# A change to a kernel

A Trainium2 kernel in raw Bass. Each change is traced through the code before it is run; then its result is given, and at the end why.

## The inputs

From the reference program:

~~~python
D_MODEL = 1024
BATCH = 1
SEQ = 512
DEPTH = 1
HEAD_DIM = D_MODEL // 16
RET_HEADS = 8
NSA_HEADS = 8
NSA_KV_GROUPS = 2
HEADS_PER_GROUP = NSA_HEADS // NSA_KV_GROUPS
RET_WIDTH = RET_HEADS * HEAD_DIM
NSA_WIDTH = NSA_HEADS * HEAD_DIM
MIX_WIDTH = RET_WIDTH + NSA_WIDTH
KV_WIDTH = NSA_KV_GROUPS * HEAD_DIM
RET_CHUNK = 128
RET_ROPE_BASE = 10000.0
NSA_ROPE_BASE = 500000.0
ROPE_DIM = HEAD_DIM // 4
CMP_BLOCK = 32
CMP_STRIDE = 16
CMP_HIDDEN = 256
SLC_BLOCK = 64
SLC_TOPK = 16
WINDOW = 512
NSA_QBLK = 64
NEG = -1e30
BIG = 1e9
EPS = 1e-6
SPLITS = (RET_WIDTH, RET_WIDTH, RET_WIDTH, RET_WIDTH, NSA_WIDTH, 6 * KV_WIDTH, 3 * NSA_HEADS, NSA_WIDTH)
PROJ_WIDTH = sum(SPLITS)
MLA_HEADS = 8
QK_NOPE = 64
QK_ROPE = 32
QK_HEAD = QK_NOPE + QK_ROPE
V_HEAD = 64
Q_LORA = 256
KV_LORA = 128
ROPE_THETA = 10000.0
Q_BLOCK = 128
RWKV_HEADS = 8
RWKV_HEAD = 64
RWKV_DIM = RWKV_HEADS * RWKV_HEAD
DECAY_LORA = 64
AAA_LORA = 64
GATE_LORA = 128
GN_EPS = 64e-5
PEER_HEADS = 8
TOPK = 16
def setup_inputs(seed=0):
    out = dict(first_inputs(seed))
    for name, value in second_inputs(seed + 1).items():
        if name != "x":
            out[name + "_2"] = value
    return out
def setup_inputs(seed=0):
    import zlib
    import numpy as np
    out = dict(_drawn_inputs(seed))
    spreads = {}
    factors = {'g_post': 3.475,
     'cmp_pe_k': 8.0,
     'cmp_w1_k': 3.345,
     'cmp_w2_k': 3.394,
     'cmp_pe_v': 8.0,
     'norm_mix_2': 5.172,
     'q_a_norm_2': 64.0,
     'w_uq_2': 19.383,
     'kv_a_norm_2': 64.0,
     'q_norm_2': 64.0,
     'k_norm_2': 64.0,
     'w_decay_up_2': 64.0,
     'w_aaa_up_2': 3.54,
     'aaa_base_2': 5.076,
     'k_k_2': 64.0,
     'k_a_2': 7.406,
     'r_k_2': 4.053,
     'ln_x_w_2': 64.0,
     'ln_x_b_2': 200.0,
     'norm_ffn_2': 37.6,
     'w_ukv_2': 4.844,
     'w_o_mla_2': 4.837,
     'decay_base_2': 8.0,
     'w_query_2': 8.0,
     'sub_keys1_2': 8.0,
     'sub_keys2_2': 8.0,
     'expert_down_2': 8.0,
     'expert_up_2': 8.0}
    for name, (base, spread) in spreads.items():
        noise = np.random.default_rng([zlib.crc32(name.encode()), seed]).standard_normal(out[name].shape)
        drawn = base * np.exp(spread * noise) if base else spread * noise
        out[name] = __import__('jax').numpy.asarray(drawn.astype(out[name].dtype))
    for name, factor in factors.items():
        out[name] = (out[name] * factor).astype(out[name].dtype)
    return out
~~~

## The kernel

This version passes the check below. Parts that the changes do not touch are left out, as marked.

~~~python
from contextlib import ExitStack
from dataclasses import dataclass
import numpy as np
import concourse.bass as bass
from concourse import mybir
F32 = mybir.dt.float32
F32R = mybir.dt.float32r
BF16 = mybir.dt.bfloat16
I32 = mybir.dt.int32
U32 = mybir.dt.uint32
ALU = mybir.AluOpType
ACT = mybir.ActivationFunctionType
AXX = mybir.AxisListType.X
ADD, SUB, MUL, MAX, MIN, EQ, POW = (ALU.add, ALU.subtract, ALU.mult, ALU.max, ALU.min, ALU.is_equal, ALU.pow)
P = 128
NT = 4
D = 1024
NJ = 8
# ... lines 19 to 76 left out
    def then_inc(self, sem, n):
        return self
# ... lines 79 to 84 left out
    def up(self, *key):
        self.n += self.step
        self.values[key] = self.n
        return self.sem, self.step
# ... lines 89 to 92 left out
    def now(self):
        return (self, self.n)
# ... lines 95 to 100 left out
    def wait_ge(self, *values):
        for v in values:
            if v is None:
                continue
            s, n = v
            n = s.total if n is None else n
            if self.e is not None and self.seen.get(id(s), 0) < n:
                self.seen[id(s)] = n
                self.e.wait_ge(s.sem, n)
# ... lines 110 to 113 left out
class Slots:
    every = []
    def __init__(self, views, order=None, turns=None):
        self.views, self.order, self.turns, self.of, self.back = views, order, turns, {}, {}
        if order is not None:
            self.of = {k: i % len(views) for i, k in enumerate(order)}
            self.before = {k: order[i - len(views)] for i, k in enumerate(order) if i >= len(views)}
        Slots.every.append(self)
        self.reset()
    def reset(self):
        self.n, self.held, self.used = 0, {}, set()
    def take(self, *key, at=None):
        if self.order is not None:
            prev = self.before.get(key)
        else:
            if at is None:
                at = self.turns[self.n] if self.turns else self.n % len(self.views)
                self.n += 1
            assert key not in self.used, key
            self.used.add(key)
            self.of[key] = at
            prev = self.held.get(at)
            self.held[at] = key
        if prev is None:
            return ()
        return self.back.get(prev, ()) if Eng.counting else self.back[prev]
    def __call__(self, *key):
        return self.views[self.of.get(key, 0) if Eng.counting else self.of[key]]
    def give(self, key, *values):
        self.back[key] = values
class Space:
    def __init__(self, ap, base, size):
        self.ap, self.at, self.end = ap, base, base + size
    def get(self, *shape):
        n = int(np.prod(shape))
        assert self.at + n <= self.end, (self.at, n, self.end)
        v = self.ap[:, self.at:self.at + n]
        self.at += n
        if len(shape) == 1:
            return v
        names = "abcd"[:len(shape)]
        return v.rearrange(f"p ({' '.join(names)}) -> p {' '.join(names)}",
                           **{names[k]: shape[k] for k in range(len(shape))})
# ... lines 157 to 162 left out
def ts(E, out_, a, s1, s2, op0, op1=None):
    if not E.e:
        return SKIP
    return E.e.tensor_scalar(out_, a, s1, s2, op0, op1) if op1 is not None else E.e.tensor_scalar(out_, a, s1, None, op0)
# ... lines 167 to 170 left out
def act(E, out_, a, f, **kw):
    return E.e.activation(out_, a, f, **kw) if E.e else SKIP
def cps(E, out_, a):
    return E.e.activation(out_, a, ACT.Copy) if E.e else SKIP
# ... lines 175 to 180 left out
def mm(E, out_, l, r, start, stop):
    return E.e.matmul(out_, l, r, start=start, stop=stop) if E.e else SKIP
def dma(E, out_, in_):
    return E.e.dma_start(out_, in_) if E.e else SKIP
# ... lines 185 to 191 left out
    for _ in range(n):
        next(stream, None)
def drain(stream):
    for _ in stream:
# ... lines 196 to 205 left out
def build(nc, A, out):
    Sig.every.clear()
    Slots.every.clear()
    ctx = ExitStack()
    with ctx:
        T, V, S, G, Q = [Eng() for _ in range(5)]
# ... lines 212 to 216 left out
        def arrival(name):
            return Sig(ctx.enter_context(nc.semaphore(name)), 16)
# ... lines 219 to 227 left out
        NCST = sum(CST.values())
# ... lines 229 to 234 left out
        with nc.sbuf_tensor("low", [P, nlow], F32) as low, nc.sbuf_tensor("high", [P, nph], F32) as high:
# ... lines 236 to 239 left out
        root = Space(low[:, :], 0, nlow)
        cst = root.get(NCST)
        C = {}
        o = 0
        for k, n in CST.items():
            C[k] = cst[:, o:o + n]
            o += n
        ident = C["ident"]
        nhalf = C["nhalf"]
        identb = root.get(64).bitcast(BF16)
        cmaskb = root.get(64).bitcast(BF16)
        hT = root.get(NJ, 512)
        gt1_2 = root.get(D)
        gt2_2 = root.get(D)
        colm = root.get(64)
# ... lines 255 to 261 stand in the diff
        assert root.at == nlow
        hTl = rview(hT_at, NJ, 512)
        wlo = [rview(wslot_at + 4096 * i, 4096) for i in range(NW)]
        hTh = rview(hi_at, NJ, 512)
        whi = [rview(hi_at + 4096 * (i + 1), 4096) for i in range(2)]
        banks = [ctx.enter_context(nc.psum_tensor(f"ps{i}", [P, 512], F32))[:, :] for i in range(8)]
        ps, po = Slots(banks[0:6]), Slots(banks[6:8])
        def jn(ap, n=512):
            return ap[:, 0:NJ * n].rearrange("p (j n) -> p j n", j=NJ)
        def rows8(src):
            return src.rearrange("(j p) n -> p j n", p=P)
        def q_weights(key, *pairs, at=None):
            Q.wait_ge(*W.take(*key, at=at))
            k = W.of[key]
            for view, src in pairs:
                dma(Q, view(W.views[k]), src).then_inc(*dw[k].up(*key))
        def loaded(*key):
            return dw[W.of[key]](*key) if key in W.of else None
        def cosr(k):
            return trig[:, k, 0, :]
        def sinr(k):
            return trig[:, k, 1, :]
# ... lines 284 to 290 stand in the diff
        pos = phase.get(16)
        G1 = phase.get(D)
        tmp0 = phase.rest()
        xt0 = tmp0.get(NT, D)
        ang, kk_, rr_ = [tmp0.get(9, 32) for _ in range(3)]
        nsat = tmp0.get(5, 16)
# ... lines 297 to 302 stand in the diff
        MOD += [("row", "w_ada", 2, 0, half, G1) for half in range(2)]
        MOD += [("col", "w_ada_2", w, 1, half, base) for w, base in ((0, 16), (1, 24), (3, 32), (4, 40)) for half in range(2)]
        MOD += [("row", "w_ada_2", w, 1, half, dst) for w, dst in ((2, gt1_2), (5, gt2_2)) for half in range(2)]
# ... lines 306 to 320 stand in the diff
                    ts(V, acc, w[:, j, :], c, None, MUL).then_inc(*dvem.up("sum", m, j))
# ... lines 322 to 334 stand in the diff
                i = mm(T, b, ones, acc, True, True)
            i.then_inc(*pem.up("close", m))
# ... lines 337 to 351 stand in the diff
            tt(V, sh, sh, bcol[:, bat:bat + 8], ADD).then_inc(*dve.up("sh", key))
            tt(V, sc, sc, bcol[:, bat + 8:bat + 16], ADD).then_inc(*dve.up("sc", key))
            V.wait_ge(dve("sc", key))
            stt(V, sc, sc, 1.0, gp, ADD, MUL).then_inc(*dve.up("cols", key))
        def s_norm(t, x, xh, ss, sa, sg, *ready):
            S.wait_ge(*ready)
            act(S, xh[:, t, :], x[:, t, :], ACT.Square, accum_out=ss[:, t:t + 1]).then_inc(*sa.up("sq", t))
            if t % 2 == 0:
                S.wait_ge(sg("rms", t), sa("sq", t))
                act(S, xh[:, t, :], x[:, t, :], ACT.Copy, scale=ss[:, 4 + t:5 + t]).then_inc(*sa.up("xh", t))
        def v_norm(t, x, xh, ss, sa, sv, sg):
            r = ss[:, 4 + t:5 + t]
            V.wait_ge(sa("sq", t))
            ts(V, r, ss[:, t:t + 1], 1.0 / D, 1e-6, MUL, ADD).then_inc(*sv.up("ms", t))
            if t % 2:
                V.wait_ge(sg("rms", t))
                ts(V, xh[:, t, :], x[:, t, :], r, None, MUL).then_inc(*sv.up("xh", t))
# ... lines 369 to 372 left out
        def pe_hT(xh, st, sp, sa, sv):
            T.wait_ge(*[(sv if t % 2 else sa)("xh", t) for t in range(NT)], d_cst.end())
            for j in range(NJ):
                T.wait_ge(*ps.take("hT", st, j))
                b = ps("hT", st, j)
                for t in range(NT):
                    i = tr(T, b[:, t * P:(t + 1) * P], xh[:, t, j * P:(j + 1) * P], ident)
                i.then_inc(*sp.up("hT", j))
        def s_hT(st, base, sp, sa, cols):
            for j in range(1, NJ, 2):
                S.wait_ge(sp("hT", j), cols)
                act(S, hT[:, j, :], ps("hT", st, j), ACT.Identity, scale=colm[:, base + 8 + j:base + 9 + j],
                    bias=colm[:, base + j:base + j + 1]).then_inc(*sa.up("hT", j))
                ps.give(("hT", st, j), sa.now())
        def v_hT(st, base, sp, sv, cols):
            for j in range(0, NJ, 2):
                V.wait_ge(sp("hT", j), cols)
                ts(V, hT[:, j, :], ps("hT", st, j), colm[:, base + 8 + j:base + 9 + j], colm[:, base + j:base + j + 1],
                   MUL, ADD).then_inc(*sv.up("hT", j))
                ps.give(("hT", st, j), sv.now())
        def sp_start():
            dma(Q, cst, A["cst"]).then_inc(*d_cst.up())
            for dst, src in ((ct[:, 0:8], "c"), (ct[:, 8:16], "c_2"), (b1c, "b_ada_c"), (gp1, "g_pre"),
                             (b2c, "b_ada_2_c"), (gp2, "norm_mix_2"), (gp3, "norm_ffn_2")):
                dma(Q, dst, A[src]).then_inc(*d_cols.up())
            dma(Q, posi[:, 0:9].bitcast(I32), A["pos"]).then_inc(*d_pos.up())
# ... lines 399 to 407 stand in the diff
            for w in range(2):
                S.wait_ge(dve0("angle", w))
# ... lines 410 to 416 stand in the diff
                g_norm(t, ss0, dve0, pool0)
            meet(G, "start")
        def dve_start():
            V.wait_ge(d_cst.end())
            cp(V, identb, ident).then_inc(*dve0.up("identb"))
            cp(V, cmaskb, C["caus"]).then_inc(*dve0.up("cmaskb"))
            V.wait_ge(act0("tanh"))
# ... lines 424 to 429 stand in the diff
            inv = C["inv"]
            tt(V, ang[:, 0:4, :], bx(pos[:, 0:4], 2, (P, 4, 32)), bx(inv[:, 0:32], 1, (P, 4, 32)), MUL).then_inc(*dve0.up())
            p4 = pos[:, 4:5]
            tt(V, ang[:, 4, 0:8], p4.to_broadcast([P, 8]), inv[:, 32:40], MUL).then_inc(*dve0.up())
            tt(V, ang[:, 4, 8:16], p4.to_broadcast([P, 8]), inv[:, 32:40], MUL).then_inc(*dve0.up())
            tt(V, ang[:, 4, 16:32], p4.to_broadcast([P, 16]), inv[:, 40:56], MUL).then_inc(*dve0.up())
            tt(V, ang[:, 5:9, 0:16], bx(pos[:, 5:9], 2, (P, 4, 16)), bx(inv[:, 40:56], 1, (P, 4, 16)), MUL).then_inc(*dve0.up())
            tt(V, ang[:, 5:9, 16:24], bx(pos[:, 0:4], 2, (P, 4, 8)), bx(inv[:, 32:40], 1, (P, 4, 8)), MUL).then_inc(*dve0.up())
            tt(V, ang[:, 5:9, 24:32], bx(pos[:, 0:4], 2, (P, 4, 8)), bx(inv[:, 32:40], 1, (P, 4, 8)), MUL).then_inc(*dve0.up())
            pi2 = 2 * np.pi
            m1 = 6.28125
# ... lines 441 to 443 left out
            for w, shift in ((0, 0.25), (1, 0.0)):
                if w:
                    V.wait_ge(act0("sin", 0))
                V.wait_ge(dve0.now())
                ts(V, kk_, ang, float(np.float32(1 / pi2)), shift, MUL, ADD).then_inc(*dve0.up())
                V.wait_ge(dve0.now())
                ts(V, kk_, kk_, big, None, ADD).then_inc(*dve0.up())
                V.wait_ge(dve0.now())
                ts(V, kk_, kk_, big, None, SUB).then_inc(*dve0.up())
                V.wait_ge(dve0.now())
                stt(V, rr_, kk_, -m1, ang, MUL, ADD).then_inc(*dve0.up())
                V.wait_ge(dve0.now())
                stt(V, rr_, kk_, -m2, rr_, MUL, ADD).then_inc(*dve0.up())
                V.wait_ge(dve0.now())
                stt(V, rr_, kk_, -m3, rr_, MUL, ADD).then_inc(*dve0.up())
                V.wait_ge(dve0.now())
                if shift:
                    ts(V, rr_, rr_, float(np.pi / 2), None, ADD).then_inc(*dve0.up())
                    V.wait_ge(dve0.now())
                lim = float(np.float32(3.1415925))
                ts(V, rr_, rr_, lim, -lim, MIN, MAX).then_inc(*dve0.up("angle", w))
            for t in range(NT):
# ... lines 466 to 479 stand in the diff
            PIECES[i], PIECES[i + 1] = PIECES[i + 1], PIECES[i]
        def pe_mod_side():
            for kind, m in PIECES:
                if kind == "c":
                    pe_mod_close(m)
                yield
        def dve_mod_side():
            for kind, m in PIECES:
                if kind == "a":
                    v_mod_sum(m, range(0, 4))
                elif kind == "b":
                    v_mod_sum(m, range(4, 8))
                else:
                    v_mod_close(m)
# ... lines 494 to 500 left out
        d_c1, d_cw = arrival("c1"), arrival("cmpw")
        ph = phase.rest()
        ph.end -= 1152
        c1 = ph.get(sum(C1.values()))
# ... lines 505 to 511 left out
        mix = ph.get(NT, D)
# ... lines 513 to 532 left out
        tmps = Slots([tmpb[:, i, :] for i in range(3)],
                     [(w, t) for w in ("rq", "rk", "sg1", "nq") for t in range(NT)] +
                     [(w, t) for t in range(NT) for w in ("ks", "kw")] + [("sg2", 0), ("sg2", 1), ("kc", 0), ("sg2", 2), ("sg2", 3)])
        rots = Slots([rotb[:, i, :] for i in range(2)], [(w, t) for w in ("rq", "nq") for t in range(NT)])
        PROJ1 = {"rq": (0, 512), "rk": (512, 512), "rv": (1024, 512), "sg1": (1536, 512), "nq": (2048, 512),
                 "kva": (2560, 512), "kvb": (3072, 280), "sg2": (3352, 512)}
        def tok(t):
            return slice(t * P, (t + 1) * P)
        def turned(key):
            return {"rq": rqT, "rk": rkT, "nq": nqT}[key]
        def pe_proj(w, t):
            n = PROJ1[w][1]
            T.wait_ge(loaded("p1", w), *ps.take(w, t))
            wv, b = jn(W("p1", w), n), ps(w, t)
            for j in range(NJ):
                i = mm(T, b[:, 0:n], hT[:, j, tok(t)], wv[:, j, :], j == 0, j == NJ - 1)
            i.then_inc(*pe1.up("proj", w, t))
            if t == NT - 1:
                W.give(("p1", w), pe1.now())
        def pe_turn(w, t, src, *ready):
            T.wait_ge(*ready, *ps.take("turn", w, t))
            b = ps("turn", w, t)
            for p in range(4):
                i = tr(T, b[:, p * P:(p + 1) * P], src[:, p * P:(p + 1) * P], ident)
            i.then_inc(*pe1.up("turn", w, t))
        def s_turn(w, t):
            S.wait_ge(pe1("turn", w, t))
            cps(S, turned(w)[:, :, tok(t)], v4(ps("turn", w, t))).then_inc(*act1.up("turn", w, t))
            ps.give(("turn", w, t), act1.now())
        def v_rope(w, t):
            s, u = halves(ps(w, t), H, 64), h3(tmps(w, t))
            dst = h3(rots("rq", t) if w == "rq" else rk[:, t, :])
            c_, s_ = bx(cosr(t), 1, (P, H, 32)), bx(sinr(t), 1, (P, H, 32))
            V.wait_ge(pe1("proj", w, t), act0("sin", 1), *tmps.take(w, t))
            if w == "rq":
                V.wait_ge(*rots.take("rq", t))
# ... lines 569 to 573 left out
        def g_rope(w, t):
            u = h3(tmps(w, t))
            dst = h3(rots("rq", t) if w == "rq" else rk[:, t, :])
# ... lines 577 to 580 left out
        def g_rope_part(sg, tm, key, x, n, half, cosa, sina, *ready, parts=P):
# ... lines 582 to 584 left out
            G.wait_ge(*ready, act0("sin", 1), *tm.take(*key))
# ... lines 586 to 593 left out
        def s_silu(w, t):
            S.wait_ge(pe1("proj", w, t), *tmps.take(w, t))
            act(S, tmps(w, t), ps(w, t), ACT.Tanh, scale=0.5).then_inc(*act1.up("tanh", w, t))
# ... lines 597 to 601 left out
        def pe_ret(t):
            for e in range(2):
                T.wait_ge(act1("turn", "rq", t), act1("turn", "rk", t), *ps.take("rs", t, e))
                rows, b = slice(64 * e, 64 * e + 64), ps("rs", t, e)
# ... lines 606 to 625 left out
        def v_ret(t):
# ... lines 627 to 660 left out
            ts(V, st[:, 0:8], st[:, 0:8], -1.0 / 64, None, MUL).then_inc(*dve1.up())
# ... lines 662 to 666 left out
            ts(V, st[:, 8:16], st[:, 8:16], 4.0 / 64, 4e-5, MUL, ADD).then_inc(*dve1.up("ms", t))
# ... lines 668 to 699 left out
        def s_kv(t):
# ... lines 701 to 704 left out
            for kind in range(3):
                src = a[:, kind * 128:(kind + 1) * 128].rearrange("p (g d) -> p g d", g=2)
                cps(S, kv_kind(kind), bx(src, 2, (P, 2, 2, 64))).then_inc(*act1.up())
            cps(S, vs[:, 0, t, :], a[:, 384:512]).then_inc(*act1.up())
            ps.give(("kva", t), act1.now())
            S.wait_ge(pe1("proj", "kvb", t))
            src = b[:, 0:128].rearrange("p (g d) -> p g d", g=2)
            cps(S, kv_kind(3), bx(src, 2, (P, 2, 2, 64))).then_inc(*act1.up())
            cps(S, vs[:, 1, t, :], b[:, 128:256]).then_inc(*act1.up())
            act(S, gl[:, t, :], b[:, 256:280], ACT.Tanh, scale=0.5).then_inc(*act1.up("kv", t))
            ps.give(("kvb", t), act1.now())
            S.wait_ge(pe1("kvT", t, 1))
            cps(S, KT[:, :, :, tok(t)], ps("kvT", t, 1).rearrange("p (x g t) -> p x g t", x=2, g=2)).then_inc(*act1.up("KT", t))
# ... lines 718 to 729 left out
        def pe_mix1():
            for w in ("rq", "rk"):
                for t in range(NT):
                    pe_proj(w, t)
                    yield
                    for x in ([t - 1] if t else []) + ([t] if t == NT - 1 else []):
                        src = rots("rq", x) if w == "rq" else rk[:, x, :]
                        pe_turn(w, x, src, pool1("rope", w, x))
                        if w == "rq":
                            rots.give(("rq", x), pe1.now())
# ... lines 740 to 759 left out
        def dve_mix1():
            for w in ("rq", "rk"):
# ... lines 762 to 780 left out
        def act_mix1():
            for w in ("rq", "rk"):
                for t in range(NT):
                    s_turn(w, t)
            for t in range(NT):
                S.wait_ge(pe1("proj", "rv", t))
                cps(S, rv[:, t, :], ps("rv", t)).then_inc(*act1.up("rv", t))
# ... lines 788 to 790 left out
            for t in range(NT):
                S.wait_ge(pe1("proj", "nq", t), *rots.take("nq", t))
                act(S, rots("nq", t), ps("nq", t), ACT.Copy, scale=0.125).then_inc(*act1.up("nq", t))
# ... lines 794 to 800 left out
        def pool_mix1():
# ... lines 802 to 804 left out
            dma(G, w2s[:, 0], rows8(A["cmp_w2_k"])).then_inc(*d_cw.up())
            dma(G, w2s[:, 1], rows8(A["cmp_w2_v"])).then_inc(*d_cw.up())
# ... lines 807 to 809 left out
            for w in ("rq", "rk"):
# ... lines 811 to 816 left out
            for t in range(NT):
                g_kv(t)
            G.wait_ge(act1("kv", NT - 1))
            ts(G, gl, gl, 1.0, None, ADD).then_inc(*pool1.up("gl"))
            meet(G, "mix1")
        def q_compress(x):
            q_weights(("cmp", x), (lambda s: s.rearrange("p (m n) -> p m n", m=16),
                                   A[("cmp_w1_k", "cmp_w1_v")[x]].rearrange("(m p) n -> p m n", p=P)))
        def sp_mix1():
            for names in (("rq",), ("rk",), ("rv",), ("sg1",), ("nq",), ("kva", "kvb"), ("sg2",)):
                if names == ("sg2",):
                    q_compress(0)
# ... lines 829 to 834 stand in the diff
        d_g1b, d_xt, d_xs1 = arrival("g1b"), arrival("xt"), arrival("xs1")
        a1 = retsp
        fl = a1.get(2048)
        flat = [fl[:, x * 1024:x * 1024 + 1024].rearrange("p (m g n) -> p m g n", m=16, g=2) for x in range(2)]
        hid = a1.get(2, 256)
        hidT = a1.get(2, 2, 64)
        hv4 = a1.get(2, 2, 4, 32)
        kcs = a1.get(2, 64)
        kcT = a1.get(64)
        vcbd = a1.get(2, 4, 64)
        ht_ = a1.get(2, 256)
        ring_a = [(a1.get(512), a1.get(512)) for _ in range(3)]
# ... lines 847 to 851 left out
        G1b = kc2[0].rearrange("p a b -> p (a b)")[:, 0:D]
        xt = a1.get(NT, D)
        def pe_compress():
            for x in range(2):
                w = W("cmp", x).rearrange("p (m n) -> p m n", m=16)
                T.wait_ge(loaded("cmp", x), dve2("flat", x), *ps.take("hid", x))
# ... lines 858 to 860 left out
                W.give(("cmp", x), pe2.now())
# ... lines 862 to 880 left out
        def v_compress():
            V.wait_ge(d_cw.end())
            for x in range(2):
                for g in range(2):
                    for aa in range(2):
                        src = kc2[x][:, g, 1 + 16 * aa:1 + 16 * aa + 512].rearrange(
                            "p (n b two) -> p b n two", n=32, b=8, two=2)[:, :, :, 0]
                        tt(V, flat[x][:, 8 * aa:8 * aa + 8, g, :], src,
# ... lines 889 to 912 left out
        def s_compress():
            for x in range(2):
                S.wait_ge(pe2("hid", x))
                act(S, ht_[0:64, x, :], ps("hid", x)[0:64, 0:256], ACT.Tanh, scale=0.5).then_inc(*act2.up("tanh", x))
            s_silu("sg2", 1)
            S.wait_ge(pe2("cmp", 0))
            act(S, kcs[0:64], bx(ps("cmp", 0)[0:64, 0:64], 1, (64, 2, 64)), ACT.Copy, scale=0.5).then_inc(*act2.up("kcs"))
            ps.give(("cmp", 0), act2.now())
            s_silu("sg2", 2)
        class Attn:
# ... lines 923 to 928 left out
                b = ps("S", self.sp, i)
# ... lines 930 to 938 left out
            def pe_product(self, i):
                it = self.items[i]
                T.wait_ge((self.sa if i % 2 else self.sv)("PT", i))
                if it.h == 0:
                    T.wait_ge(*po.take(self.sp, *it.bank))
                o_ = po(self.sp, *it.bank)[:, it.h * 64:it.h * 64 + 64]
# ... lines 945 to 947 left out
            def v_feed(self, i):
# ... lines 949 to 951 left out
                red(V, it.nmx, ps("S", self.sp, i)[:, 0:n], MAX, negate=True).then_inc(*self.sv.up("max", i))
                if it.scale != 1.0:
                    V.wait_ge(self.sv("max", i))
                    ts(V, it.nmx, it.nmx, it.scale, None, MUL).then_inc(*self.sv.up("max", i))
            def s_feed(self, i):
# ... lines 957 to 961 left out
                act(S, self.ring[i % 3][0][:, 0:n], ps("S", self.sp, i)[:, 0:n], ACT.Exp, bias=it.nmx, scale=it.scale,
                    accum_out=it.sum).then_inc(*self.sa.up("exp", i))
                ps.give(("S", self.sp, i), self.sa.now())
            def back(self, E, i):
# ... lines 966 to 971 left out
                (cps if E is S else cp)(E, self.ring[i % 3][1][:, 0:n], ps("PT", self.sp, i)[:, 0:n]).then_inc(*sig.up("PT", i))
# ... lines 973 to 1005 left out
        class Head:
# ... lines 1007 to 1013 left out
            sum: object
            nmx: object
            scale: float
            ready: object
        nsa_items = []
        for t in range(NT):
            for kind in range(2):
                for h in range(H):
                    rows, g, sv_ = slice(64 * (h % 2), 64 * (h % 2) + 64), h // 4, sm[:, t % 2, :]
# ... lines 1023 to 1138 left out
        def pool_nsa():
# ... lines 1140 to 1142 left out
            dma(G, G1b, A["g_post"].partition_broadcast(P)).then_inc(*d_g1b.up())
# ... lines 1144 to 1160 left out
        def into_hT(E, st, sp, sig, *ready):
            for j in range(1 if E is V else 0, NJ, 2):
                E.wait_ge(sp("into", j), *ready)
                (cps if E is S else cp)(E, hT[:, j, :], ps("into", st, j)).then_inc(*sig.up("into", j))
                ps.give(("into", st, j), sig.now())
        def pe_out1():
            pe_into_hT(mix, 1, pe3, *[pool2("mixed", t) for t in range(NT)])
            T.wait_ge(act3("into", 6), dve3("into", 7))
            for t in range(NT):
                for n in range(2):
                    T.wait_ge(loaded("out1", n), *ps.take("out1", t, n))
# ... lines 1172 to 1179 left out
        def dve_out1():
            V.wait_ge(dvem.now(), d_g1b.end())
            tt(V, G1, G1, G1b, MUL).then_inc(*dve3.up("G1"))
# ... lines 1183 to 1185 left out
            for t in range(NT):
                for n in range(2):
                    cs = slice(n * 512, n * 512 + 512)
                    V.wait_ge(act3("osq", t, n), dve3("G1"))
                    tt(V, y2[:, t, cs], ps("out1", t, n), G1[:, cs], MUL).then_inc(*dve3.up("y2", t, n))
# ... lines 1191 to 1194 left out
                ts(V, m, m, 1.0 / D, 1e-6, MUL, ADD).then_inc(*dve3.up("oms", t))
# ... lines 1196 to 1249 left out
        def pe_ps_side():
            for i, (blk, c0, n, t) in enumerate(JOBS):
                T.wait_ge(loaded("ps", blk), *ps.take("ps", i))
                w = jn(W("ps", blk), n)
                for j in range(NJ):
                    x = mm(T, ps("ps", i)[:, 0:n], hT[:, j, tok(t)], w[:, j, :], j == 0, j == NJ - 1)
# ... lines 1256 to 1259 left out
        def act_ps_side():
            for i, (blk, c0, n, t) in enumerate(JOBS):
# ... lines 1262 to 1264 left out
                cps(S, pst[:, i % 2, 0:n], ps("ps", i)[:, 0:n]).then_inc(*act4.up("ps", i))
# ... lines 1266 to 1282 left out
        def v_omla(it):
# ... lines 1284 to 1289 left out
            tt(V, h3(omla[:, t, :]), halves(po(pe4, t), H, 64), bx(mst[:, t, 48:56], 2, (P, H, 64)), MUL).then_inc(*dve4.up("omla", t))
# ... lines 1291 to 1298 left out
        def pe_mla():
            T.wait_ge(loaded("lat"))
# ... lines 1301 to 1317 left out
            for t in range(NT):
                for n in range(2):
                    T.wait_ge(dve4("lT", 2), loaded("ukv"), *ps.take("q", t, n))
# ... lines 1321 to 1338 left out
        def act_mla():
            S.wait_ge(d_xs1.end())
            for t in range(NT):
                S.wait_ge(pe4("lat", t))
                cps(S, lat[:, t, :], ps("lat", t)[:, 0:416]).then_inc(*act4.up("lat", t))
# ... lines 1344 to 1352 left out
            for t in range(NT):
                if t >= 2:
                    S.wait_ge(pe4("mT", t - 2, 1, 1))
                for n in range(2):
                    S.wait_ge(pe4("q", t, n))
                    cps(S, qk[:, t % 2, 0, 4 * n:4 * n + 4, :], halves(ps("q", t, n), 4, 96)).then_inc(*act4.up("q", t))
# ... lines 1359 to 1365 left out
                for which, dst in ((0, mqT), (1, mkT)):
                    for n in range(2):
                        S.wait_ge(pe4("mT", t, which, n))
                        cps(S, dst[0:96, 4 * n:4 * n + 4, tok(t)], halves(ps("mT", t, which, n), 4, P, 96)).then_inc(*act4.up("mT", t, which, n))
                        ps.give(("mT", t, which, n), act4.now())
        def dve_mla():
            V.wait_ge(act4("lsq"))
            ts(V, mst[:, :, 0:1], mst[:, :, 0:1], 1.0 / 256, 1e-6, MUL, ADD).then_inc(*dve4.up())
            ts(V, mst[:, :, 1:2], mst[:, :, 1:2], 1.0 / 128, 1e-6, MUL, ADD).then_inc(*dve4.up())
            ts(V, mst[:, :, 2:3], mst[:, :, 2:3], 1.0 / 32, 1e-6, MUL, ADD).then_inc(*dve4.up("lms"))
            V.wait_ge(pool4("lrms"), d_nrm.end())
            for t in range(NT):
                ts(V, lat[:, t, 0:256], lat[:, t, 0:256], mst[:, t, 0:1], None, MUL).then_inc(*dve4.up())
                ts(V, lat[:, t, 256:384], lat[:, t, 256:384], mst[:, t, 1:2], None, MUL).then_inc(*dve4.up())
# ... lines 1380 to 1382 left out
            for j in range(3):
                V.wait_ge(pe4("lT", j))
                ts(V, lT[:, j, :], ps("lT", j), qan[:, j:j + 1], None, MUL).then_inc(*dve4.up("lT", j))
                ps.give(("lT", j), dve4.now())
            yield
            for t in range(NT):
# ... lines 1389 to 1404 left out
                ts(V, ms[:, 0:16], ms[:, 0:16], 1.0 / 64, 1e-6, MUL, ADD).then_inc(*dve4.up())
                ts(V, ms[:, 16:24], ms[:, 16:24], 1.0 / 32, 1e-6, MUL, ADD).then_inc(*dve4.up("ms", t))
# ... lines 1407 to 1418 left out
        def pool_mla():
            G.wait_ge(d_xs1.end())
            dma(G, nrm[:, 0, :], A["q_norm_2"].partition_broadcast(P)).then_inc(*d_nrm.up())
            dma(G, nrm[:, 1, :], A["k_norm_2"].partition_broadcast(P)).then_inc(*d_nrm.up())
# ... lines 1423 to 1511 left out
        def sp_rows():
# ... lines 1513 to 1515 left out
            for (nm, n), view in zip(ROWS, row_of):
                dma(Q, view, A[nm].partition_broadcast(P)).then_inc(*d_row.up())
# ... lines 1518 to 1540 left out
        def s_low(t):
# ... lines 1542 to 1544 left out
            act(S, pr[:, 1664:1792], pr[:, 1664:1792], ACT.Tanh, scale=0.5).then_inc(*act5.up("low", t))
        def v_low(t):
            gd = prs[t % 2][:, 1664:1792]
            V.wait_ge(act5("low", t))
            ts(V, gd, gd, 0.5, 0.5, MUL, ADD).then_inc(*dve5.up("low", t))
# ... lines 1550 to 1561 left out
        def pe_up(t):
            T.wait_ge(dve5("loT", t), loaded("up"))
            for x in range(3):
                T.wait_ge(*ps.take("up", t, x))
            mm(T, ps("up", t, 0), loT[0:64, 0], wup[0:64, 0:512], True, True).then_inc(*pe5.up())
            mm(T, ps("up", t, 1), loT[64:128, 0], wup[64:128, 0:512], True, True).then_inc(*pe5.up())
            mm(T, ps("up", t, 2), loT[:, 1], wup[:, 512:1024], True, True).then_inc(*pe5.up("up", t))
        def v_up(t):
            V.wait_ge(pe5("up", t), d_row.end())
            tt(V, L, ps("up", t, 0), dbase, ADD).then_inc(*dve5.up())
            ps.give(("up", t, 0), dve5.now())
            tt(V, a_, ps("up", t, 1), abase, ADD).then_inc(*dve5.up("up", t))
            ps.give(("up", t, 1), dve5.now())
        def s_up(t):
# ... lines 1576 to 1578 left out
            cps(S, gs[t % 2], ps("up", t, 2)).then_inc(*act5.up("g", t))
            ps.give(("up", t, 2), act5.now())
            S.wait_ge(dve5("up", t))
            act(S, L, L, ACT.Tanh, scale=0.5).then_inc(*act5.up())
            act(S, a_, a_, ACT.Tanh, scale=0.5).then_inc(*act5.up("up", t))
        def v_key(t):
# ... lines 1585 to 1587 left out
            ts(V, L, L, -0.5 * EM05, -0.5 * EM05, MUL, ADD).then_inc(*dve5.up("L", t))
            ts(V, a_, a_, 0.5, 0.5, MUL, ADD).then_inc(*dve5.up())
# ... lines 1590 to 1593 left out
            ts(V, rs, rs, 1e-24, None, MAX).then_inc(*dve5.up("kkms", t))
# ... lines 1595 to 1602 left out
        def v_mean(t):
# ... lines 1604 to 1607 left out
            ts(V, rs[:, 16:24], rs[:, 16:24], -1.0 / 64, None, MUL).then_inc(*dve5.up())
# ... lines 1609 to 1616 left out
        def v_var(t):
# ... lines 1618 to 1621 left out
            ts(V, rs[:, 24:32], rs[:, 24:32], 1.0 / 64, 64e-5, MUL, ADD).then_inc(*dve5.up("yms", t))
# ... lines 1623 to 1678 left out
        def pe_gates():
            for n in range(4):
                w = jn(W.views[GATE_SLOT[n % 2]])
                for t in range(NT):
                    T.wait_ge(loaded("gate", n), *po.take("gate", n, t))
# ... lines 1684 to 1691 left out
        def act_gates():
            for n in range(4):
                for t in range(NT):
# ... lines 1695 to 1700 left out
                    act(S, wup[:, 1024 + 512 * k:1536 + 512 * k], po("gate", n, t), ACT.Tanh, scale=0.5).then_inc(*actg.up(n, t))
                    po.give(("gate", n, t), actg.now())
                    yield
        def sp_gates():
            for n in range(4):
                Q.wait_ge(*W.take("gate", n, at=GATE_SLOT[n % 2]))
                dma(Q, jn(W.views[GATE_SLOT[n % 2]]), rows8(A["w_in_2"][:, 2208 + n * 512:2720 + n * 512])).then_inc(
# ... lines 1708 to 1725 left out
        def pe_rwkv():
# ... lines 1727 to 1735 left out
            for t in range(NT):
# ... lines 1737 to 1760 left out
                                    i = mm(T, ps("mm", t, half_, e)[CH[c], o:o + 128].rearrange("p (a b) -> p a b", a=2),
                                           BK[CH[e], p, kind, CH[c]], X1[CH[e], p, :, CH[c]], True, True)
# ... lines 1763 to 1814 left out
                for c in range(2):
# ... lines 1816 to 1823 left out
                    if c == 0:
                        T.wait_ge(*po.take("y", t))
# ... lines 1826 to 1889 left out
                           halves(ps("mm", t, half_, e), 2, 256), mk, MUL).then_inc(*dve5.up("mm", t, half_, e))
# ... lines 1891 to 1931 left out
        def act_rwkv():
# ... lines 1933 to 1940 left out
            for t in range(NT):
# ... lines 1942 to 1946 left out
                act(S, e1, ps("cum", t), ACT.Exp, scale=-1.0).then_inc(*act5.up("e1n", t))
# ... lines 1948 to 1953 left out
                for n, dst in ((0, X1[:, :, 0]), (2, BK[:, :, 0])):
                    S.wait_ge(pe5("x", t, n))
                    cps(S, dst, v4(ps("x", t, n))).then_inc(*act5.up("x", t, n))
                    ps.give(("x", t, n), act5.now())
                step(gates, 4)
                for l in range(1, 6):
                    for e in range(2):
                        step(gates)
                        S.wait_ge(pe5("t1", t, l, e))
                        cps(S, T1b[e], v64(ps("t1", t, l, e))).then_inc(*act5.up("t1", t, l, e))
# ... lines 1964 to 1968 left out
                cps(S, BV, ps("bv", t)).then_inc(*act5.up("bv", t))
# ... lines 1970 to 1973 left out
                cps(S, U, ps("u", t)).then_inc(*act5.up("u", t))
# ... lines 1975 to 1977 left out
                for c in range(2):
                    cps(S, WT[:, c], v64(ps("wt", t, c))).then_inc(*act5.up("wt", t))
# ... lines 1980 to 1987 left out
                cps(S, y_, po("y", t)).then_inc(*act5.up("y", t))
# ... lines 1989 to 2051 left out
        STREAM = [rows8(A[nm]) for nm in ("w_o_mla_2", "w_o_rwkv_2")]
# ... lines 2053 to 2069 left out
        def q_block(i):
            src = STREAM[i]
# ... lines 2072 to 2122 left out
        def pe_split_into(w):
            src = omla if w == 0 else orr
# ... lines 2125 to 2594 left out
        def turns():
# ... lines 2596 to 2726 left out
        for _ in range(2):
# ... lines 2728 to 2787 left out
    A = {}
    for name, (shape, dt) in shapes.items():
        A[name] = nc.dram_tensor("in_" + name, shape, dt, kind="ExternalInput").ap()
    for name, shape in (("xs", (512, D)), ("ps", (513, RW)), ("orw", (512, 512)), ("gd", (16, P, P, 32)), ("gt", (2, P, NT, D)), ("au", (NE_, P, 2048))):
        A[name] = nc.dram_tensor("scratch_" + name, shape, F32, kind="Internal").ap()
# ... lines 2793 to 2802 left out
~~~

## The check

Each version is built for the chip and then run in the instruction-level simulator with its race detector on. The run must end, and the outputs must be finite and agree with the reference within bounds. A version can fail by a data race, a semaphore race, a deadlock, NaN or inf, wrong values, a read of memory that it has not written, or a refusal by the build. The simulator fills memory that was never written with NaN and refuses most reads of bytes that still belong to an earlier tile.

## Change 1, to the kernel above

~~~diff
--- before.py
+++ after.py
@@ -255,7 +255,7 @@
         ccol = root.get(16)
         trig = root.get(9, 2, 32)
         NW = 3
-        W = Slots([root.get(4096) for _ in range(NW)], turns=[int(k) for k in "012012021012102101222201212120120120"])
+        W = Slots([root.get(4096) for _ in range(NW)], turns=[int(k) for k in "10212021012102101222201212120120120"])
         dw = [arrival(f"w{i}") for i in range(NW)]
         phase = Space(high[:, :], 0, nph)
         whole = phase.rest()
@@ -284,7 +284,7 @@
         d_cst, d_cols, d_pos, d_x, d_rows = [arrival(n) for n in ("cst", "cols", "pos", "x", "rows")]
         pe0, dve0, act0, pool0 = four("start")
         pem, dvem = steps(T, "pe_mod"), steps(V, "dve_mod")
-        ct = phase.get(32)
+        ct, cch = phase.get(32), phase.get(8)
         gcols = phase.get(24 + 8 + 48 + 8 + 8)
         b1c, gp1, b2c, gp2, gp3 = (gcols[:, 0:24], gcols[:, 24:32], gcols[:, 32:80], gcols[:, 80:88], gcols[:, 88:96])
         posi = phase.get(16)
@@ -297,6 +297,8 @@
         xh0 = tmp0.get(NT, D)
         ss0 = tmp0.get(16)
         accs0 = Slots([tmp0.get(512) for _ in range(2)])
+        ada3 = tmp0.get(4096)
+        d_ada3 = arrival("ada3")
         end = Space(high[:, :], nph - 1152, 1152)
         ones, accs1 = end.get(P), Slots([end.get(512) for _ in range(2)])
         MOD = [("col", "w_ada", w, 0, half, 8 * w) for w in range(2) for half in range(2)]
@@ -306,15 +308,33 @@
         NMOD = len(MOD)
         def acc_of(m):
             return accs0 if m < 4 else accs1
+        PE_BLOCKS = (1, 1, 2, 2)
+        def mod_weights(m):
+            return (ada3, d_ada3(3)) if m == 3 else (W("ada", m), loaded("ada", m))
+        def mod_banks(m):
+            return po if m < 4 else ps
+        def blocks_of(m):
+            return 4 - PE_BLOCKS[m] if m < 4 else 4
         def q_mod(m):
             _, src, w, _, half, _ = MOD[m]
             c = w * D + half * 512
-            q_weights(("ada", m), (jn, rows8(A[src][:, c:c + 512])))
+            if m == 3:
+                dma(Q, jn(ada3), rows8(A[src][:, c:c + 512])).then_inc(*d_ada3.up(3))
+            else:
+                q_weights(("ada", m), (jn, rows8(A[src][:, c:c + 512])))
+        def pe_mod_blocks(m):
+            w, arrived = mod_weights(m)
+            T.wait_ge(arrived, dve0("cch"), *po.take("mod", m))
+            for n in range(blocks_of(m), 4):
+                for j in range(NJ):
+                    i = mm(T, po("mod", m)[:, n:n + 1], jn(w)[:, j, n * P:(n + 1) * P], cch[:, j:j + 1], j == 0, j == NJ - 1)
+            i.then_inc(*pem.up("blocks", m))
         def v_mod_sum(m, js):
             cc = MOD[m][3]
             if js[0] == 0:
-                V.wait_ge(loaded("ada", m), dve0("cc"), *acc_of(m).take(m))
-            w, acc = jn(W("ada", m)), acc_of(m)(m)
+                V.wait_ge(mod_weights(m)[1], dve0("cc"), *acc_of(m).take(m))
+            c = slice(0, blocks_of(m) * P)
+            w, acc = jn(mod_weights(m)[0])[:, :, c], acc_of(m)(m)[:, c]
             for j in js:
                 c = ccol[:, cc * 8 + j:cc * 8 + j + 1]
                 if j == 0:
@@ -322,13 +342,15 @@
                 else:
                     V.wait_ge(dvem("sum", m, j - 1))
                     stt(V, acc, w[:, j, :], c, acc, MUL, ADD).then_inc(*dvem.up("sum", m, j))
-            if js[-1] == NJ - 1:
-                W.give(("ada", m), dvem.now())
+            if js[-1] == NJ - 1 and m != 3:
+                W.give(("ada", m), dvem.now(), pem("blocks", m) if m < 4 else None)
         def pe_mod_close(m):
-            T.wait_ge(dvem("sum", m, NJ - 1), *ps.take("mod", m))
-            acc, b = acc_of(m)(m), ps("mod", m)
+            T.wait_ge(dvem("sum", m, NJ - 1))
+            if m >= 4:
+                T.wait_ge(*ps.take("mod", m))
+            acc, b = acc_of(m)(m), mod_banks(m)("mod", m)
             if MOD[m][0] == "col":
-                for n in range(4):
+                for n in range(blocks_of(m)):
                     i = mm(T, b[:, n:n + 1], acc[:, n * P:(n + 1) * P], nhalf[:, 0:1], True, True)
             else:
                 T.wait_ge(pool1("ones"))
@@ -337,15 +359,15 @@
             acc_of(m).give((m,), pem.now())
         def v_mod_close(m):
             kind, _, _, _, half, to = MOD[m]
-            b = ps("mod", m)
-            V.wait_ge(pem("close", m))
+            b = mod_banks(m)("mod", m)
+            V.wait_ge(pem("close", m), pem("blocks", m) if m < 4 else None)
             if kind == "col":
                 ts(V, colm[:, to + 4 * half:to + 4 * half + 4], b[:, 0:4], -2.0, None, MUL).then_inc(*dvem.up("close", m))
             else:
                 d_ = to[:, half * 512:half * 512 + 512]
                 V.wait_ge(d_rows.end())
                 tt(V, d_, b, d_, ADD).then_inc(*dvem.up("close", m))
-            ps.give(("mod", m), dvem.now())
+            mod_banks(m).give(("mod", m), dvem.now())
         def v_finish_cols(base, bcol, bat, gp, dve, key):
             sh, sc = colm[:, base:base + 8], colm[:, base + 8:base + 16]
             V.wait_ge(dvem.now(), d_cols.end())
@@ -399,9 +421,6 @@
             dma(Q, xt0, A["x"].rearrange("(t p) d -> p t d", p=P)).then_inc(*d_x.up())
             for m in range(4):
                 q_mod(m)
-            dma(Q, G1, A["b_ada_r"][2 * D:3 * D].partition_broadcast(P)).then_inc(*d_rows.up())
-            dma(Q, gt1_2, A["b_ada_2_r"][2 * D:3 * D].partition_broadcast(P)).then_inc(*d_rows.up())
-            dma(Q, gt2_2, A["b_ada_2_r"][5 * D:6 * D].partition_broadcast(P)).then_inc(*d_rows.up())
         def act_start():
             S.wait_ge(d_cols.end())
             act(S, ct[:, 16:32], ct[:, 0:16], ACT.Tanh, scale=0.5).then_inc(*act0.up("tanh"))
@@ -410,7 +429,14 @@
                 act(S, trig[:, :, w, :], rr_, ACT.Sin).then_inc(*act0.up("sin", w))
             for t in range(NT):
                 s_norm(t, xt0, xh0, ss0, act0, pool0, d_x.end())
-            s_hT(0, 0, pe0, act0, dve0("cols", 0))
+            for j in range(NJ):
+                S.wait_ge(pe0("hT", j))
+                cps(S, hT[:, j, :], ps("hT", 0, j)).then_inc(*act0.up("raw", j))
+                ps.give(("hT", 0, j), act0.now())
+            for j in range(1, NJ, 2):
+                S.wait_ge(dve0("cols", 0), act0("raw", j))
+                act(S, hT[:, j, :], hT[:, j, :], ACT.Identity, scale=colm[:, 8 + j:9 + j],
+                    bias=colm[:, j:j + 1]).then_inc(*act0.up("hT", j))
             meet(S, "start")
         def pool_start():
             for t in range(NT):
@@ -424,6 +450,8 @@
             stt(V, ccol, ct[:, 16:32], 1.0, ct[:, 0:16], ADD, MUL).then_inc(*dve0.up("cc2"))
             V.wait_ge(dve0("cc2"))
             ts(V, ccol, ccol, 0.5, None, MUL).then_inc(*dve0.up("cc"))
+            V.wait_ge(dve0("cc"))
+            ts(V, cch, ccol[:, 0:8], -0.5, None, MUL).then_inc(*dve0.up("cch"))
             V.wait_ge(d_pos.end())
             cp(V, pos[:, 0:9], posi[:, 0:9].bitcast(I32)).then_inc(*dve0.up("pos"))
             V.wait_ge(dve0("pos"))
@@ -466,14 +494,21 @@
                 v_norm(t, xt0, xh0, ss0, act0, dve0, pool0)
             for m in range(4):
                 v_mod_sum(m, range(NJ))
-                v_mod_close(m)
+                if m:
+                    v_mod_close(m - 1)
+            v_mod_close(3)
             v_finish_cols(0, b1c, 0, gp1, dve0, 0)
-            v_hT(0, 0, pe0, dve0, dve0("cols", 0))
+            for j in range(0, NJ, 2):
+                V.wait_ge(act0("raw", j), dve0("cols", 0))
+                ts(V, hT[:, j, :], hT[:, j, :], colm[:, 8 + j:9 + j], colm[:, j:j + 1], MUL, ADD).then_inc(*dve0.up("hT", j))
             meet(V, "start")
         def pe_start():
+            pe_mod_blocks(0)
+            pe_hT(xh0, 0, pe0, act0, dve0)
             for m in range(4):
+                if m:
+                    pe_mod_blocks(m)
                 pe_mod_close(m)
-            pe_hT(xh0, 0, pe0, act0, dve0)
             meet(T, "start")
         PIECES = [(kind, m) for m in range(4, NMOD) for kind in ("a", "b", "c")]
         for i in range(2, len(PIECES) - 1, 3):
@@ -829,6 +864,9 @@
                 for w in names:
                     c, n = PROJ1[w]
                     q_weights(("p1", w), (lambda s, n=n: jn(s, n), rows8(A["w_in"][:, c:c + n])))
+                if names == ("rq",):
+                    for row, src, at in ((G1, "b_ada_r", 2), (gt1_2, "b_ada_2_r", 2), (gt2_2, "b_ada_2_r", 5)):
+                        dma(Q, row, A[src][at * D:at * D + D].partition_broadcast(P)).then_inc(*d_rows.up())
                 for _ in range(1 if names == ("sg2",) else NT * len(names)):
                     yield
         pe2, dve2, act2, pool2 = four("nsa")
~~~

### Trace

1. The diff, hunk by hunk.
 - `W` turns lose one digit; first entries become 1,0,2.
 - `phase` gains `cch` (8 words); `tmp0` gains `ada3` (4096 words) and semaphore `ada3`.
 - New helpers. `q_mod(3)` loads `ada3`. `pe_mod_blocks` multiplies weights by `cch` in a `po` bank. `v_mod_sum` covers fewer columns for m < 4.
 - `pe_mod_close`/`v_mod_close` use `po` for m < 4.
 - The three `d_rows` DMAs leave `sp_start`.
 - ACT copies hT raw, then scales odd j in place; DVE scales even j in place.
 - DVE computes `cch` and closes m-1 after summing m. PE runs blocks 0, hT, then the rest.
 - `sp_mix1` issues the row DMAs after `rq`.

2. Turns. The old string is "0120" plus a tail beginning "12021012"; the new one is "102" plus that same tail. Takes for m = 0,1,2 get slots 1,0,2, and m=3 takes none, so `rq` consumes the first tail digit, 1, as before. Its predecessor in slot 1 is now ("ada",0). The next are `rk` or a later mod in slot 2, whose predecessor is ("ada",2). Later assignments are unchanged.

3. Can `rq` overwrite slot 1 while PE still reads it? The release is `W.give(("ada", m), dvem.now(), pem("blocks", m) ...)`, covering both readers. Both readers also passed their 16-wait on `dw[1]` before the increments toward 32 are issued, so the reused semaphore has no ambiguous wait. m=3 has its own semaphore with a single DMA.

4. Does a keyed value inside a give resolve? The body of the signal call is left out. `wait_ge` skips a bare None and turns a None count into the total, and `for _ in range(2)` is shown without its body. If a stale None survived, the wait would be skipped. The printed lines do not show one, so this stays a small residual.

5. Arithmetic of blocks. For m=0, `blocks_of` is 3: PE does n=3 and DVE sums columns 0..383. For m=2 and m=3 it is 2: PE does n=2,3 and DVE sums 0..255. PE output column n is the sum over j of w[:,j,nP:(n+1)P] transposed times `cch[:, j]`, shape [128,1]. `cch` is -0.5 times `ccol[:, 0:8]`, and all m < 4 entries of MOD have cc = 0. The close multiplies by -2.0, giving w·c. DVE's columns go through `nhalf`, whose -0.5 follows from the old close with the same -2.0. Both halves agree in scale.

6. The name `c` in `v_mod_sum` is first the slice, used for `w` and `acc`, then rebound to the scalar in the loop after both views exist. `w[:, j, :]` is [128,384] against acc [128,384]. For m >= 4 the slice is 0:512, as before.

7. PSUM accumulation. In one `po` bank PE writes column n with start at j==0, then seven additions. For m=2, n=3 starts after n=2 has finished; the Trainium skill's PSUM page says a first matmul clears only bits over the bank and quadrants, not data. The close then writes columns 0..1 with start. No group is open while another starts, so columns 2,3 keep their sums.

8. Bank rotation. `po` takes for m=0..3 go to banks 6,7,6,7. blocks(2) waits for `po.give(("mod",0))`, the DVE close 0; blocks(3) waits for close 1. DVE reads bank 6 for close 0 only after `pem("close",0)` and `pem("blocks",0)`. PE may meanwhile write bank 7. No two engines meet in a bank.

9. Deadlock check. DVE: sum0, sum1, close0, sum2, close1, sum3, close2, close3. PE: blocks0, hT, close0, blocks1, close1, blocks2, close2, blocks3, close3.
 - sum2 needs accs0 slot 0, released by PE close0, which needs sum0 and hT.
 - hT needs xh, and the norms precede the sums on DVE.
 - hT j=6,7 need ps banks 0,1, given by ACT's raw copies, which wait only on `pe0("hT", j)`.
 - blocks2 needs DVE close0, which follows sum1 and needs PE close0. blocks3 needs close1, which follows sum2 and needs PE close1, already issued.
 The order is acyclic, including the last trip: close3 needs sum3, whose acc slot comes from PE close1.

10. ps rotation. Previously 4 mod takes plus 8 hT takes left n at 12; now n is 8. Every take still waits for the one six earlier, and the first six later takes still wait on hT j=2..7. The banks are separate tensors, so the shift by four only renames them. For `po`, four takes on two banks leave its turn where it was.

11. hT in place. ACT writes raw j and releases the ps bank with `act0.now()`. DVE's even update waits `act0("raw", j)` and `dve0("cols", 0)`. ACT's odd update waits both too, so its own read after write has a semaphore. Columns 8+j and j match base 0. Can projections read the raw hT? PE, ACT and DVE each reach `meet` only after emitting these; the body of `meet` is left out, and both affine updates still carry the "hT" keys.

12. Removed waits. `pe_hT` moved ahead of close 0 and waits `d_cst.end()`, so `nhalf` is loaded earlier than its reader. `cch` is written after `dve0("cc")`, and PE waits `dve0("cch")`. DVE's `ccol` producer is waited for before it is read. SBUF fp32 operands suit both engines.

13. Row DMAs. Readers are the row closes (m=4 onward), which wait `d_rows.end()`. Q issues the rows after `rq`, whose slot depends only on sum0 and blocks0. `G1` lies before `tmp0` and `ph`, so no mix1 buffer overlaps it; `gt1_2` and `gt2_2` are in root. Nothing printed between start and those closes reads or writes them. A late arrival therefore only delays DVE.

14. Space. `tmp0` printed needs 4096+864+80+4096+16+1024+4096 = 14272 words. `nph` is left out, so the total cannot be formed; `cch` adds 32 bytes ahead of what is later taken from `phase`. `ada3` shares bytes with mix1 buffers, which are separated by the start meeting. `ones` and `accs1` sit in the last 1152 words, and whether `ada3` reaches them depends on `nph`.

15. Weighing. No printed line yields a fault. The riskiest new access is PE's read of the weight slot beside DVE's, closed by the give naming `pem("blocks", m)`; the next is the in-place hT update, closed by `act0("raw", j)`. The residual lies in the unseen `nph`, signal call and `meet`. The forecast is a pass.

Verdict before the run: it passes the check (chance of passing: 84 in 100).

### Result

The version passed the check. It also gave the right result on a Trainium2 chip.

## Why change 1 passed

A near version deadlocked:

~~~text
DeadlockException: Deadlock detected!
simulate(): machine quiescent with 55 timeline(s) still parked — deadlock:
  core 0 I-1623: parked on SemWait { wait: SyncWait { sync_type: semaphore, id: 108, ant_name: Some("pe_start"), wait_mode: sem_ge_imm, wait_value: Some(6), wait_reg: None }, receive_overhead_ns: 8 }
  core 0 I-4136: parked on SemWait { wait: SyncWait { sync_type: semaphore, id: 112, ant_name: Some("pe_mod"), wait_mode: sem_ge_imm, wait_value: Some(2), wait_reg: None }, receive_overhead_ns: 7 }
[cut]
~~~

From that version to this one:

~~~diff
--- before.py
+++ after.py
@@ -312,4 +312,6 @@
         def mod_weights(m):
             return (ada3, d_ada3(3)) if m == 3 else (W("ada", m), loaded("ada", m))
+        def mod_banks(m):
+            return po if m < 4 else ps
         def blocks_of(m):
             return 4 - PE_BLOCKS[m] if m < 4 else 4
@@ -323,8 +325,8 @@
         def pe_mod_blocks(m):
             w, arrived = mod_weights(m)
-            T.wait_ge(arrived, dve0("cch"), *ps.take("mod", m))
+            T.wait_ge(arrived, dve0("cch"), *po.take("mod", m))
             for n in range(blocks_of(m), 4):
                 for j in range(NJ):
-                    i = mm(T, ps("mod", m)[:, n:n + 1], jn(w)[:, j, n * P:(n + 1) * P], cch[:, j:j + 1], j == 0, j == NJ - 1)
+                    i = mm(T, po("mod", m)[:, n:n + 1], jn(w)[:, j, n * P:(n + 1) * P], cch[:, j:j + 1], j == 0, j == NJ - 1)
             i.then_inc(*pem.up("blocks", m))
         def v_mod_sum(m, js):
@@ -347,5 +349,5 @@
             if m >= 4:
                 T.wait_ge(*ps.take("mod", m))
-            acc, b = acc_of(m)(m), ps("mod", m)
+            acc, b = acc_of(m)(m), mod_banks(m)("mod", m)
             if MOD[m][0] == "col":
                 for n in range(blocks_of(m)):
@@ -358,5 +360,5 @@
         def v_mod_close(m):
             kind, _, _, _, half, to = MOD[m]
-            b = ps("mod", m)
+            b = mod_banks(m)("mod", m)
             V.wait_ge(pem("close", m), pem("blocks", m) if m < 4 else None)
             if kind == "col":
@@ -366,5 +368,5 @@
                 V.wait_ge(d_rows.end())
                 tt(V, d_, b, d_, ADD).then_inc(*dvem.up("close", m))
-            ps.give(("mod", m), dvem.now())
+            mod_banks(m).give(("mod", m), dvem.now())
         def v_finish_cols(base, bcol, bat, gp, dve, key):
             sh, sc = colm[:, base:base + 8], colm[:, base + 8:base + 16]
~~~

The place most likely to break is the new PE order: `pe_mod_blocks(0)` takes a bank before `pe_hT`, and `pe_mod_close(0)` comes after it. That bank is given back only by DVE's `v_mod_close(0)`, which waits for `pem("close", 0)`.

In the near version the bank came from `ps`, six banks taken in turn. Mod 0 held bank 0, hT j=0 to 4 took banks 1 to 5, and j=5 came round to bank 0. PE would then wait there for DVE's close, DVE for PE's close, and PE's close stood behind hT.

The message fits. `pe_start` value 6 is the hT j=5 increment, which ACT awaits. `pe_mod` value 2 is close 0, after blocks 0 made it 1, which DVE awaits. PE's own park is in the cut part, so it is likely rather than shown.

Here `*po.take("mod", m)` and `mod_banks` keep mods 0 to 3 in the two `po` banks. hT j=0 to 5 take the six free `ps` banks, and j=6 and 7 wait only for ACT's raw copies of j=0 and 1. Mod 2 waits for close 0, which PE has by then issued. The deciding rule comes from the code: a slot's release must not depend on work queued behind the wait for it.

The trace in hindsight. The forecast was right. Step 9 decided it by walking both queues: hT j=6 and 7 need only raw copies, blocks 2 needs close 0, and close 0 is already issued. Step 8 placed mods 0 to 3 in banks 6, 7, 6, 7. Step 15 ranked the weight slot and the in-place hT update as riskiest and did not name the pool choice, though step 9 had closed it.

Steps 4, 11 and 14 rested on left-out lines (the signal call, `meet`, `nph`). The pass settles that these did no harm in this build.

To carry over. When a producer is moved ahead of a loop that takes banks from the same rotating pool, count the takes until its bank comes round again, and check that its release does not wait for an instruction queued behind that loop on the same engine.
